# A change to a kernel

A Trainium2 kernel in raw Bass. Each change is traced through the code before it is run; then its result is given, and at the end why.

## The inputs

From the reference program:

~~~python
D_MODEL = 1024
BATCH = 1
SEQ = 256
DEPTH = 2
D_CONV = D_MODEL
CONV_GROUPS = 8
SHORT_CONV_K = 3
D_RNN = D_MODEL
RNN_HEADS = 4
RNN_HEAD_DIM = D_RNN // RNN_HEADS
RNN_CONV_K = 4
LRU_C = 8.0
N_BRANCH = 2
D_FF = 2816
D_IN = 3 * D_CONV + 2 * D_RNN + N_BRANCH * D_MODEL
SPLITS = (D_CONV, 2 * D_CONV, 3 * D_CONV, 3 * D_CONV + D_RNN, 3 * D_CONV + 2 * D_RNN)
ALPHA = (2.0 * DEPTH) ** 0.25
BETA = (8.0 * DEPTH) ** -0.25
LN_EPS = 1e-5
CTX_LEN = 256
GRID_W = 64
NORM_EPS = 1e-6
HY_WIDTH = 1024
HY_SHORT = 3
HY_EMB = 33
HY_BANDS = (HY_EMB - 1) // 2
HY_HIDDEN = 64
HY_TARGET = 1e-2
HY_SHORT_DECAY_PCT = 0.3
HY_LONG_DECAY_PCT = 1.5
ATT_HEADS = 8
ATT_KV_HEADS = 2
HEAD_DIM = 128
ATT_WIDTH = ATT_HEADS * HEAD_DIM
Q_BLOCK = 128
ROPE_THETA = 10000.0
EVEN_MIX = HY_WIDTH + ATT_WIDTH
EVEN_SPLITS = (3 * HY_WIDTH, HY_WIDTH, ATT_WIDTH, ATT_KV_HEADS * HEAD_DIM, ATT_KV_HEADS * HEAD_DIM, ATT_WIDTH)
EVEN_IN = sum(EVEN_SPLITS)
ML_HEADS = 8
ML_QK = 128
ML_V = 256
def setup_inputs(seed=0):
    out = dict(first_inputs(seed))
    for name, value in second_inputs(seed + 1).items():
        if name != "x":
            out[name + "_2"] = value
    return out
def setup_inputs(seed=0):
    import zlib
    import numpy as np
    out = dict(_drawn_inputs(seed))
    spreads = {}
    factors = {'b_merge': 4.488,
     'rc_b': 3.362,
     'rg_b': 8.0,
     'g_pre_2': 3.146,
     'g_post_2': 3.855,
     'e_conv_b_2': 5.447,
     'e_filt_freq_2': 8.0,
     'e_q_norm_2': 8.0,
     'e_k_norm_2': 8.0,
     'o_conv_b_2': 60.568,
     'o_head_norm_2': 23.979}
    for name, (base, spread) in spreads.items():
        noise = np.random.default_rng([zlib.crc32(name.encode()), seed]).standard_normal(out[name].shape)
        drawn = base * np.exp(spread * noise) if base else spread * noise
        out[name] = jnp.asarray(drawn.astype(out[name].dtype))
    for name, factor in factors.items():
        out[name] = (out[name] * factor).astype(out[name].dtype)
    return out
~~~

## The kernel

This version passes the check below. Parts that the changes do not touch are left out, as marked.

~~~python
from contextlib import ExitStack
import concourse.bass as bass
import numpy as np
from concourse import mybir
F32 = mybir.dt.float32
I32 = mybir.dt.int32
F32R = mybir.dt.float32r
ACT = mybir.ActivationFunctionType
ALU = mybir.AluOpType
P = 128
D = 1024
KT = D // P
SEQ = 256
# ... lines 14 to 33 left out
LCOL = {}
# ... lines 35 to 39 left out
LCOLS = _at
# ... lines 41 to 44 left out
ROWS = 2 * SEQ
GRID_W = 64
# ... lines 47 to 51 left out
ML_HEADS, ML_V = 8, 256
# ... lines 53 to 87 left out
def number_blocks():
    block, half, n, h = {}, {}, 0, 0
# ... lines 90 to 108 left out
    slot, before, after, last = {}, {}, {}, {}
# ... lines 110 to 152 left out
        if place in MOD_GROUPS:
# ... lines 154 to 201 left out
def plan_banks():
    segments = {
# ... lines 204 to 219 left out
        "ml": (ML_HEADS, in_turn(("q", 0), ("k", 1), ("v", 0, 2), ("v", 1, 3), ("o", 0), ("z", 1), ("mb", 4),
# ... lines 221 to 232 left out
def build(nc, weights, mods, cols, lnrows, consts, cols2, hy_consts, filt, gate_w, ctx_rows, x, out):
    plan = plan_banks()
    n_blocks = weights.shape[0]
    with ExitStack() as ctx:
# ... lines 237 to 242 left out
        def place(name, shape, dt=F32, offset=None):
            if offset is None:
                offset = at[0]
                at[0] += -(-4 * int(np.prod(shape[1:])) // 32) * 32
            return nc.alloc_sbuf_tensor_at(name, shape, dt, offset=offset)
# ... lines 248 to 280 left out
        arena_at = at[0]
        arena = place("arena", [P, (SBUF_END - arena_at) // 32 * 8])
        x2_hi = place("x2_hi", [P, KT, ROWS], F32R, xt_at)
        xt = place("xt", [P, KT, ROWS], F32, arena_at)
        x2_lo = place("x2_lo", [P, KT, ROWS], F32R, arena_at)
        gt_hi = place("gt_hi", [P, FT, SEQ], F32R, arena_at)
        gt_lo = place("gt_lo", [P, FT, SEQ], F32R, arena_at + 4 * FT * SEQ)
        top = [0]
        def part(n, *dims):
            view = arena[:, top[0]:top[0] + n]
            top[0] += n
            if len(dims) == 2:
                view = view.rearrange("p (a b) -> p a b", a=dims[0])
            return view
        top[0] = 2 * FT * SEQ
        warm = arena[:, 0:512]
        sg = part(1024, 2, 512)
        top[0] = 0
        c_sb = part(512, 2, SEQ)
        ctmp = part(1024, 4, SEQ)
        ut_at, ut = arena_at + 4 * top[0], part(2048, KT, SEQ)
        xct_at, xct = arena_at + 4 * top[0], part(2048, KT, SEQ)
        th_i_at, th_i = arena_at + 4 * top[0], part(2048, KT, SEQ)
        th_r_at, th_r = arena_at + 4 * top[0], part(2048, KT, SEQ)
        a_t_at, a_t = arena_at + 4 * top[0], part(2048, KT, SEQ)
        gy_at, gy = arena_at + 4 * top[0], part(2048, KT, SEQ)
        th_g_at, th_g = arena_at + 4 * top[0], part(4096, 2 * KT, SEQ)
        ut_hi = place("ut_hi", [P, KT, SEQ], F32R, arena_at + 4 * top[0])
# ... lines 309 to 314 left out
        mt_hi = place("mt_hi", [P, KT, SEQ], F32R, th_r_at)
        mt_lo = place("mt_lo", [P, KT, SEQ], F32R, xct_at)
        second = KT * ROWS
        top[0] = second
        mixt_at, mixt = arena_at + 4 * top[0], part(2 * KT * ROWS, 2 * KT, ROWS)
        heads_at = top[0]
# ... lines 321 to 323 left out
        tail = top[0]
        prod = part(8 * P).rearrange("p (c k w n) -> p c k w n", c=2, k=2, w=2)
        unfolded = part(2 * SEQ, 2, SEQ)
        top[0] = heads_at
        window = part(2 * D, 2, D)
        f_abs = window
        filt_sb = place("filt_sb", [P, FILTCOLS], F32, arena_at + 4 * top[0])
        f_mag = part(2 * D, 2, D)
        top[0] = FT * SEQ * 2
        sin_out, sin_in = ([part(SEQ) for _ in range(2)] for _ in range(2))
        mod_at = (SBUF_END - arena_at) // 32 * 8 - 512
        mod_rows = arena[0:98, mod_at:mod_at + 2 * P].rearrange("p (m n) -> p m n", m=2)
        mod_w = [arena[:, at_:at_ + BLK].rearrange("p (k n) -> p k n", k=KT)
                 for at_ in (2 * FT * SEQ + 1024, 2 * FT * SEQ + 1024 + BLK)]
# ... lines 338 to 342 left out
        mixt_hi = place("mixt_hi", [P, 2 * KT, ROWS], F32R, xt_at)
        mixt_lo = place("mixt_lo", [P, 2 * KT, ROWS], F32R, mixt_at)
        top[0] = second + KT * ROWS
        pad = part(3 * 2 * (SEQ + 2)).rearrange("p (c w n) -> p c w n", c=3, w=2)
        conved = part(3 * ROWS, 3, ROWS)
        hy_g = part(ROWS)
        assert top[0] <= heads_at
        hy_gt = place("hy_gt", [P, 4, P], F32, cv_at)
        z512 = z[:].rearrange("p r (h n) -> p (r h) n", h=2)
        top[0] = heads_at
        k_t = part(KV_HEADS * ROWS, KV_HEADS, ROWS)
        v_sb = part(4 * 256, 4, 256)
        q_sb = part(2 * ROWS, 2, ROWS)
        p_sb = part(2 * ROWS, 2, ROWS)
        q_sq = z512[:, 3, :]
        pt_sb = part(6 * SEQ, 6, SEQ)
        th_a = part(2 * ROWS, 2, ROWS)
# ... lines 360 to 365 left out
        twice = [slice(HY_HIDDEN * j, HY_HIDDEN * (j + 1)) for j in range(2)]
        hy_w3 = [filt_sb[rows_, SEQ + 2 * HY_HIDDEN:FILTCOLS - 4] for rows_ in twice]
        hyf = filt_sb[:, FILTCOLS - 4:FILTCOLS]
        top[0] = second
        mt2_at, mt2 = arena_at + 4 * top[0], part(2 * KT * SEQ, 2 * KT, SEQ)
        mt2_lo = place("mt2_lo", [P, 2 * KT, SEQ], F32R, mt2_at)
        g_at = arena_at + 4 * top[0]
        g_i, g_b, g_c, g_m, g_t, g_u = (part(ROWS) for _ in range(6))
        hi_parts = ((6, g_at), (4, bcast_at + 4 * D), (4, cv_at), (2, z_at + 4 * 3 * 512))
# ... lines 375 to 387 left out
        assert top[0] >= heads_at
        dec_at, dec = arena_at + 4 * top[0], part(2 * 4 * SEQ).rearrange("p (d k t) -> p d k t", d=2, k=4)
        gw = place("gw", [P, KT, P], F32, dec_at)
        gw_lo = place("gw_lo", [P, KT, P], F32R, dec_at)
        gw_hi = place("gw_hi", [P, KT, P], F32R, dec_at + 4 * KT * P)
# ... lines 393 to 400 stand in the diff
        z_ml = part(2 * SEQ, 2, SEQ)
        den = part(32)
        banks = ctx.enter_context(nc.psum_tensor("banks", [P, 8, 512], F32))
        yacc = banks[:, 4:8, :].rearrange("p (r h) n -> p r (h n)", r=RT)
        wt_in = [sem(f"wt_in{s}") for s in range(RING)]
        full = [sem(f"full{b}") for b in range(8)]
        free = [sem(f"free{b}") for b in range(8)]
# ... lines 408 to 424 left out
        m_done = sem("m_done")
        names = ("ctx_in", "hy_in", "gw_in", "cond_done", "unfolded", "mod_a", "mod_b", "var_done", "dev_done", "ssq_done", "gain_done", "gcol_done",
                 "sin_in", "sin_out", "f_done", "abs_in", "abs_out", "conv_done", "copied", "th_done", "hg_in",
                 "prod_done", "mix_done", "sq_done", "root2", "kn_done", "k_done", "qg_done", "rope_done", "row_ok",
# ... lines 429 to 435 stand in the diff
        out_done = sem("out_done")
        block = ctx.enter_context(nc.Block())
        def uses_before(i, key):
            if key[0] == "layer":
                bank, n, _ = plan["layer", i][key[1:]]
                return bank, n
            bank, n, per = plan[key[0]][key[1:]]
# ... lines 443 to 458 left out
        def norm_col(name, l, n, k):
            at_ = l * LCOLS + LCOL[name] + 8 * n + k
            return colsb[:, at_:at_ + 1]
# ... lines 462 to 490 left out
        def second_used(eng, h):
# ... lines 492 to 504 left out
            elif kind == "qkv":
                filled(eng, rest[0], "ml", *(("k",), ("v", 1))[side])
            else:
                filled(eng, rest[0], "ml", "oz"[side])
# ... lines 509 to 531 left out
        def _(sp):
# ... lines 533 to 546 left out
            for r in range(RT):
                for half in range(2):
                    cols_ = slice(half * 512, (half + 1) * 512)
                    sp.wait_ge(S2["out_ready"], 2 * r + half + 1)
                    sp.dma_start(out[:, r * P:(r + 1) * P, cols_].rearrange("o p d -> p (o d)"), xrow[:, r, cols_])\
# ... lines 552 to 554 left out
        def _(pool):
# ... lines 556 to 571 left out
            def load_rows(l, n):
                if 3 * l + n:
                    pool.wait_ge(S2["rows_ok"], 3 * l + n)
# ... lines 575 to 609 left out
        def _(pe):
# ... lines 611 to 744 left out
            def rows(l, n, src_hi, src_lo, kind, *key, halves, depth, ready, between=None):
                def products(h, r, u, low):
                    _, hi, lo = half_views(h)
                    half, k = (u0[h] + u) // depth, (u0[h] + u) % depth
# ... lines 749 to 753 left out
                    if low and k == depth - 1:
                        mm.then_inc(full[4 + 2 * r + half], 1)
# ... lines 756 to 785 left out
            def filters(q):
# ... lines 787 to 798 left out
                elif q in (4, 5):
                    t = q - 4
                    pe.wait_ge(S2["sin_out"], 2)
                    for c in range(4):
                        b = use("f3", t, c)
                        group(banks[:, b, :], [(sin_out[1][twice[c % 2], t * P:(t + 1) * P],
                                                hy_w3[c % 2][:, c * 512:(c + 1) * 512])],
                              done=b)
# ... lines 807 to 825 left out
            def group(out, pairs, done=None):
                for n, (lhs, rhs) in enumerate(pairs):
                    mm = nc.tensor.matmul(out, lhs, rhs, start=n == 0, stop=n == len(pairs) - 1)
                if done is not None:
                    mm.then_inc(full[done], 1)
                return mm
# ... lines 832 to 875 left out
            def tile_t(out, h, t, cols_n=ROWS, c0=0, ready=None):
                _, hi, lo = half_views(h)
                part_, cols_ = slice(t * P, (t + 1) * P), slice(c0, c0 + cols_n)
# ... lines 879 to 908 left out
            def turn_all(src):
                for r in range(4):
                    pe.wait_ge(S2[("row_act", "row_dve")[r % 2]], r // 2 + 1)
# ... lines 912 to 917 left out
            def turn_segment(w):
                for r in range(2):
                    pe.wait_ge(S2[("row_act", "row_dve")[r]], 2 + w + 1)
# ... lines 921 to 1037 left out
            def out_half(seg, kind, j, side, s_hi, s_lo, tiles, key, ready):
# ... lines 1039 to 1043 left out
                def products(r, u, low):
                    k = k0 + u
                    rows_ = slice(r * P, (r + 1) * P)
                    out_ = banks[:, plan[seg]["y", *key(h, r)][0], :]
# ... lines 1048 to 1052 left out
                if last:
# ... lines 1054 to 1056 left out
                    for r in range(tiles):
# ... lines 1058 to 1060 left out
                        mm.then_inc(full[plan[seg]["y", *key(h, r)][0]], 1)
# ... lines 1062 to 1074 left out
            def even_half(j, side):
                out_half("even_y", "ey", j, side, lambda k, rows_: mixt_hi[:, k, rows_],
                         lambda k, rows_: mixt_lo[:, k, rows_], 4, lambda h, r: (h, r),
                         lambda k: pe.wait_ge(S2["mix_split"], k + 1))
# ... lines 1079 to 1083 left out
            for t in range(2):
                pe.wait_ge(S2["sq_done"], t + 1)
                b = take(pe, 0, "kv", "kss", t)
                group(banks[:, b, :], [(ones, th_a[:, t, :])], done=b)
# ... lines 1088 to 1090 left out
            for t in range(2):
                pe.wait_ge(S2["kn_done"], t + 1)
                b = take(pe, 0, "kv", "kr", t)
                group(banks[:, b, 0:SEQ], [(perm, k_t[:, t, 0:SEQ])], done=b)
# ... lines 1095 to 1122 left out
            pe.wait_ge(S2["gw_split"], 1)
            def gate_columns(b, w):
                cols_ = slice(w * SEQ, (w + 1) * SEQ)
                out = banks[:, b, cols_]
                for k in range(KT):
                    if k % 2 == 0:
                        pe.wait_ge(S2["x2_hi"], KT + 4 * w + k // 2 + 1)
                    nc.tensor.matmul(out, gw_hi[:, k, :], x2_hi[:, k, cols_], start=k == 0, stop=False)
                    nc.tensor.matmul(out, gw_lo[:, k, :], x2_hi[:, k, cols_], start=False, stop=False)
                for k in range(KT):
                    if k % 2 == 0:
                        pe.wait_ge(S2["x2_split"], KT + 4 * w + k // 2 + 1)
                    mm = nc.tensor.matmul(out, gw_hi[:, k, :], x2_lo[:, k, cols_], start=False, stop=k == KT - 1)
                return mm
            def queries(i):
                b = take(pe, i, "ml", "q")
                tile_t(banks[:, b, 0:SEQ], HALF_OF[DEPTH, "qkv", i, 0], 0, SEQ).then_inc(full[b], 1)
            def keys(i):
                b = take(pe, i, "ml", "k")
                tile_t(banks[:, b, :], HALF_OF[DEPTH, "qkv", i, 0], 1).then_inc(full[b], 1)
            def value_tile(i, r):
                b = take(pe, i, "ml", "v", r // 2) if r % 2 == 0 else plan["ml"]["v", r // 2][0]
# ... lines 1145 to 1147 left out
            def output_gates(i):
                b = take(pe, i, "ml", "o")
                for r in range(RT):
                    mm = tile_r(banks[:, b, r * ML_V:(r + 1) * ML_V], HALF_OF[DEPTH, "oz", i, 0], r)
                mm.then_inc(full[b], 1)
                b = take(pe, i, "ml", "z")
# ... lines 1154 to 1159 left out
            keys_bank, first_keys = take(pe, 0, "ml", "k"), HALF_OF[DEPTH, "qkv", 0, 0]
# ... lines 1161 to 1164 left out
            tile_t(banks[:, keys_bank, SEQ:ROWS], first_keys, 1, SEQ, SEQ).then_inc(full[keys_bank], 1)
# ... lines 1166 to 1189 left out
            def odd_half(j, side):
                out_half("odd_y", "oy", j, side, lambda k, rows_: mt2_hi[k // 2][:, k % 2, rows_],
                         lambda k, rows_: mt2_lo[:, k, rows_], RT, lambda h, r: (r, h),
                         lambda k: pe.wait_ge(S2["mt_split"], k // 2 + 1))
            for i in range(ML_HEADS):
                if i:
                    output_gates(i)
                b = take(pe, i, "ml", "mb")
# ... lines 1198 to 1202 left out
                for half in range(2):
                    b = take(pe, i, "ml", "s", half)
                    for j in range(2):
                        kt = 2 * (1 - half) + j
                        mm = group(banks[:, b, j * SEQ:(j + 1) * SEQ], [(k_ml[:, kt * P:(kt + 1) * P], q_ml[:])])
                    mm.then_inc(full[b], 1)
                if i + 1 < ML_HEADS:
# ... lines 1210 to 1213 left out
                    for h in range(2):
                        gain_rows(take(pe, 0, "tail", "gg", h), 1, 0, h)
                    odd_half(0, 0)
                released(pe, i, "ml", "v", 0)
                released(pe, i, "ml", "v", 1)
                for d in range(2):
                    pe.wait_ge(S2["pml_done"], 4 * i + 2 * d + 2)
# ... lines 1221 to 1229 stand in the diff
                else:
                    odd_half(0, 1)
                    odd_half(1, 0)
                pe.wait_ge(S2["hn_done"], 2 * i + 2)
                b = take(pe, i, "ml", "t")
# ... lines 1235 to 1242 left out
        def _(act):
# ... lines 1244 to 1296 left out
            def copy(dst, src, then=None, func=ACT.Copy, **kw):
                x = nc.scalar.activation(dst, src, func, **kw)
                if then is not None:
                    x.then_inc(then, 1)
# ... lines 1301 to 1408 left out
            def dev_copy(dst, var, n):
                act.wait_ge(S2["root_in"], n)
# ... lines 1411 to 1434 left out
            act.wait_ge(S2["root_x"], 1)
# ... lines 1436 to 1456 left out
            for i in range(KT):
# ... lines 1458 to 1475 left out
                copy(unfolded[:, 0, :], banks[:, b, SEQ:ROWS])
# ... lines 1477 to 1504 left out
            def weights_exp(h, rows_):
                for r in rows_:
                    act.wait_ge(S2["p_done"], 4 * h + r + 1)
                    b = plan["heads"]["s", r][0]
                    n = ROWS if r < RT else SEQ
# ... lines 1510 to 1556 left out
            for j in range(3):
                for side in range(0 if j else 1, 2):
                    after(DEPTH, "ey", j, side)
                if j == 1:
                    act.wait_ge(S2["gw_in"], 16)
                    copy(gw_hi[:], gw[:], S2["gw_hi"])
# ... lines 1563 to 1574 left out
            act.wait_ge(S2["root_x"], 2)
            copy(yrow[:, 0, :], xrow[:, 0, :], S2["row_act"], scale=rs[:, 6:7])
            act.wait_ge(S2["gain_done"], 2)
            def segment(w):
                cols_ = slice(w * SEQ, (w + 1) * SEQ)
                for q in range(4):
                    if q % 2 == 0:
                        b = filled(act, 0, "odd", "pre", w, q)
                        for k in (2 * q, 2 * q + 1):
                            x = A.activation(xt[:, k, cols_], banks[:, b, (k % 2) * SEQ:(k % 2 + 1) * SEQ], ACT.Identity,
# ... lines 1585 to 1589 left out
                    copy(x2_hi[:, 2 * q:2 * q + 2, cols_], xt[:, 2 * q:2 * q + 2, cols_], S2["x2_hi"])
# ... lines 1591 to 1594 left out
            act.wait_ge(S2["root_x"], 3)
            copy(yrow[:, 2, :], xrow[:, 2, :], S2["row_act"], scale=rs[:, 30:31])
# ... lines 1597 to 1605 left out
            def ml_in(i):
                b = filled(act, i, "ml", "q")
                act.wait_ge(S2["qk_conv"], i + 1)
                copy(q_pad[:, 1:1 + SEQ], banks[:, b, 0:SEQ], free[b])
                b = filled(act, i, "ml", "k")
                copy(k_pad[:, :, 1:1 + SEQ], banks[:, b, :].rearrange("p (w n) -> p w n", w=2), free[b])
                if i == 0:
                    b = filled(act, 0, "odd", "gq")
                    copy(g_b[0:32, 0:SEQ], banks[0:32, b, SEQ:ROWS])
                    copy(g_b[0:32, SEQ:ROWS], banks[0:32, b, 0:SEQ])
                    copy(g_b[32:64, :], banks[32:64, b, :])
                    A.drain().then_inc(S2["gate_rows"], 1)
                    act.sem_inc(free[b], 1)
                    ml_silu(0)
# ... lines 1620 to 1626 stand in the diff
                copy(z512[:, 0, 0:SEQ], q_ml[:], None, ACT.Tanh, scale=0.5)
                copy(z512[:, 1, :], k_ml[:], S2["qk_th"], ACT.Tanh, scale=0.5)
            def ml_gates(i):
                b = filled(act, i, "ml", "o")
                copy(o_ml[:].rearrange("p a b -> p (a b)"), banks[:, b, :], free[b], ACT.Tanh, scale=0.5)
                if i < ML_HEADS - 1:
                    after(DEPTH, "oz", i, 0)
                if i == 0:
                    act.wait_ge(S2["gate_ab"], 2)
                    copy(g_u[0:64, 0:SEQ], g_u[0:64, SEQ:ROWS], S2["em_in"], ACT.Exp, scale=-1.0)
                b = filled(act, i, "ml", "z")
                copy(z_ml[:].rearrange("p a b -> p (a b)"), banks[:, b, :], S2["ml_th"], ACT.Tanh, scale=0.5)
            def mix_rounded(i):
                act.wait_ge(S2["t_done"], 2 * i + 2)
                copy(mt2_hi[i], mt2[:, 2 * i:2 * i + 2, :], S2["mt_hi"])
            for i in range(ML_HEADS):
# ... lines 1643 to 1652 left out
                if i == ML_HEADS - 1:
                    after(DEPTH, "oz", i, 0)
                b = filled(act, i, "ml", "mb")
# ... lines 1656 to 1658 left out
                for d in range(2):
                    mb = banks[:, b, d * SEQ:(d + 1) * SEQ]
                    for kt in range(2):
                        copy(dec[:, d, kt, :], mb, None, ACT.Exp, scale=-1.0, bias=ml_c[:, MLC + 4 * d + kt:MLC + 4 * d + kt + 1])
                    kt, r = (0, 1) if d == 0 else (1, 0)
                    copy(dec[:, d, 2 + kt, r * P:(r + 1) * P], banks[:, b, d * SEQ + r * P:d * SEQ + (r + 1) * P], None,
                         ACT.Exp, scale=-1.0, bias=ml_c[:, MLC + 4 * d + 2 + kt:MLC + 4 * d + 3 + kt])
                for d in range(2):
                    for r in range(2):
# ... lines 1668 to 1673 stand in the diff
                for d in range(2):
                    for r in range(RT):
                        b = filled(act, i, "ml", "n", d, r)
                        copy(den[:, 2 * d + r:2 * d + r + 1], banks[:, b, ML_V:ML_V + 1], S2["den_in"])
                act.wait_ge(S2["ml_ss_in"], i + 1)
                for r in range(RT):
                    copy(p_ml[:, 0, 0, :], h_ml[:, r, :], S2["ml_ss"], ACT.Square, accum_out=den[:, 16 + r:17 + r])
                    A.drain()
            for j in range(3):
                for side in range(2):
                    after(DEPTH, "oy", j, side)
                if j == 0:
                    mix_rounded(ML_HEADS - 1)
# ... lines 1687 to 1693 left out
        def _(dve):
            v = nc.vector
            def features_lo(l, n, split):
                for b in range(4):
                    dve.wait_ge(x_hi_done, 8 * split + 2 * b + 2)
                    x = banks[:, b, :]
                    if l is not None:
                        x = z512[:, b, :]
                        for k in (2 * b, 2 * b + 1):
                            half = slice((k % 2) * SEQ, (k % 2 + 1) * SEQ)
                            v.tensor_scalar(x[:, half], banks[:, b, half], norm_col("ln_g", l, n, k),
                                            norm_col("ln_b", l, n, k), ALU.mult, ALU.add)
                        v.drain()
                    v.tensor_tensor(x_lo[:, 2 * b:2 * b + 2, :].rearrange("p k n -> p (k n)"), x,
                                    x_hi[:, 2 * b:2 * b + 2, :].rearrange("p k n -> p (k n)").bitcast(F32),
                                    ALU.subtract).then_inc(free[b], 1)
            def flat(t):
                return t.rearrange("p a b -> p (a b)")
            def mod_add(group):
                b = filled(dve, *mod_key("mcol", group))
                for i, m in enumerate(MOD_SETS[group]):
# ... lines 1715 to 1729 left out
            def sine_angle(n, key):
# ... lines 1731 to 1737 left out
                v.tensor_scalar(w_, w_, MAGIC, None, ALU.subtract)
                for part_ in TWO_PI_PARTS:
                    v.drain()
                    v.scalar_tensor_tensor(u, w_, -part_, u, ALU.mult, ALU.add)
                v.drain()
                v.tensor_scalar(u, u, PI_BELOW, -PI_BELOW, ALU.min, ALU.max).then_inc(S2["sin_in"], 1)
            def filters(q):
# ... lines 1745 to 1748 left out
                elif q in (4, 5):
                    t = q - 4
                    for c in range(4):
                        b = filled(dve, DEPTH - 1, "layer", "f3", t, c)
                        cols_ = slice((c % 2) * 512, (c % 2 + 1) * 512)
                        dst = (f_sum, window)[c // 2]
                        v.tensor_tensor(dst[:, t, cols_], window[:, t, cols_], banks[:, b, :], ALU.mult)\
                            .then_inc(free[b], 1)
                elif q == 6:
# ... lines 1758 to 1760 left out
                    v.tensor_tensor(flat(f_dif[:]), flat(f_sum[:]), flat(window[:]), ALU.subtract)
# ... lines 1762 to 1772 left out
            def weights_lo(h):
                dve.wait_ge(w_hi_done, h + 1)
                raw, hi, lo = half_views(h)
                v.tensor_tensor(lo, raw, hi.bitcast(F32), ALU.subtract).then_inc(w_lo_done, 1)
# ... lines 1777 to 1792 left out
            def row_sum(l, n, r, half, alpha):
                cols_ = slice(half * 512, (half + 1) * 512)
                b = filled(dve, l, "layer", "y", n, r, half)
                v.scalar_tensor_tensor(z[:, r, cols_], xrow[:, r, cols_], alpha, banks[:, b, :], ALU.mult, ALU.add)\
                    .then_inc(free[b], 1)
                v.drain()
                v.bn_stats(stats[:, r, half, :], z[:, r, cols_])
# ... lines 1800 to 1802 left out
            def norm(l, n, alpha, eps):
                for r in range(RT):
# ... lines 1805 to 1813 left out
                    if (l, n) != (DEPTH - 1, 2):
# ... lines 1815 to 1821 left out
                        if r == 0:
                            v.tensor_scalar(xrow[:, r, :], z[:, r, :], mv[:, r, 0:1], y, ALU.subtract, ALU.mult)                                .then_inc(norm_done, 1)
                        else:
                            for half in range(2):
                                cols_ = slice(half * 512, (half + 1) * 512)
                                v.tensor_scalar(xrow[:, r, cols_], z[:, r, cols_], mv[:, r, 0:1], y, ALU.subtract,
# ... lines 1828 to 1831 left out
                    halves = [slice(half * 512, (half + 1) * 512) for half in range(2)]
                    def centred(c0, n_cols):
                        cols_ = slice(c0, c0 + n_cols)
                        v.scalar_tensor_tensor(xrow[:, r, cols_], z[:, r, cols_], mv[:, r, 0:1], bcast[:, 0, cols_],
                                               ALU.subtract, ALU.mult)
# ... lines 1837 to 1846 left out
                    for cols_ in halves:
                        x = v.scalar_tensor_tensor(xrow[:, r, cols_], xrow[:, r, cols_], y, bcast[:, 1, cols_],
# ... lines 1849 to 1853 left out
            def row_gained(l, n, r, step):
# ... lines 1855 to 1859 left out
                if r + step == 2:
                    x.then_inc(S2["rows_ok"], 1)
                    v.drain()
            def ffn(l, f):
                for j in range(FJ):
# ... lines 1865 to 1876 left out
                    v.tensor_tensor(lo, s, hi.bitcast(F32), ALU.subtract).then_inc(free[b], 1)
# ... lines 1878 to 1936 left out
            for l in range(DEPTH):
# ... lines 1938 to 1945 left out
                for h in range(HEADS):
                    two = slice(2 * h, 2 * h + 2)
# ... lines 1948 to 1974 left out
                    split(xc_hi[:, two, :], xc_lo[:, two, :], xct[:, two, :]).then_inc(xc_done, 1)
# ... lines 1976 to 1982 left out
                    split(ut_hi[:, two, :], ut_lo[:, two, :], ut[:, two, :]).then_inc(S2["ut_done"], 1)
# ... lines 1984 to 1986 left out
                for h in range(HEADS):
# ... lines 1988 to 1991 left out
                    two = slice(2 * h, 2 * h + 2)
# ... lines 1993 to 2031 left out
                for q in range(2):
                    for side in range(2):
                        b = filled(dve, l, "layer", "or", q, side)
                        k = 4 * q + 2 * side
                        two = slice(k, k + 2)
# ... lines 2037 to 2042 left out
                        split(mt_hi[:, two, :], mt_lo[:, two, :], mt[:, two, :]).then_inc(m_done, 1)
# ... lines 2044 to 2057 left out
            def root_of(y, v_, d, u, n):
                v.tensor_scalar(u, v_, -0.5, None, ALU.mult)
                v.drain().then_inc(S2["root_in"], 1)
                dve.wait_ge(S2["root_out"], n)
# ... lines 2062 to 2088 left out
            v.drain().then_inc(S2["root_x"], 1)
            for r in (1, 3):
                v.tensor_scalar(erow[:, r, :], xrow[:, r, :], rs[:, 28 + r:29 + r], None, ALU.mult)\
                    .then_inc(S2["row_dve"], 1)
# ... lines 2093 to 2199 left out
            def weights_max(h, rows_):
                for r in rows_:
                    b = filled(dve, h, "heads", "s", r)
                    n = ROWS if r < RT else SEQ
# ... lines 2204 to 2208 left out
            def weights_scale(h, rows_):
                for r in rows_:
                    n = ROWS if r < RT else SEQ
# ... lines 2212 to 2226 left out
            def mix_split(*tiles):
                for k in tiles:
                    dve.wait_ge(S2["mix_hi"], k + 1)
                    v.tensor_tensor(mixt_lo[:, k, :], mixt[:, k, :], mixt_hi[:, k, :].bitcast(F32), ALU.subtract)\
                        .then_inc(S2["mix_split"], 1)
# ... lines 2232 to 2237 left out
            for t in range(2):
                dve.wait_ge(S2["root2"], t + 1)
                b = plan["kv"]["kss", t][0]
# ... lines 2241 to 2270 left out
            mix_split(0, 1, 2, 3)
            weights_max(h, (2, 3))
            weights_scale(h, (2, 3))
            mix_split(4, 5, 6, 7)
            after(DEPTH, "qg", h // 2, 1)
            mix_split(*range(KT, 2 * KT - 1))
            after(DEPTH, "ey", 0, 0)
            head_out(h)
            mix_split(2 * KT - 1)
            def gained(seg, h, tiles, key, layer):
                for r in range(tiles):
                    b = plan[seg]["y", *key(h, r)][0]
# ... lines 2283 to 2285 left out
            def post(seg, tiles, key, layer):
                for p in range(tiles // 2):
                    for r in (2 * p, 2 * p + 1):
                        b = plan[seg]["y", *key(1, r)][0]
# ... lines 2290 to 2295 left out
                    for r in (2 * p, 2 * p + 1):
                        for h in range(2):
                            dve.sem_inc(free[plan[seg]["y", *key(h, r)][0]], 1)
                    v.tensor_scalar(mean, mean, 1.0 / D, 4 * NORM_EPS, ALU.mult, ALU.add)
                    if p:
# ... lines 2301 to 2304 left out
                        v.drain().then_inc(S2["root_x"], 1)
                        v.tensor_scalar(yrow[:, 1, :], xrow[:, 1, :], rs[:, 7:8], None, ALU.mult)\
                            .then_inc(S2["row_dve"], 1)
# ... lines 2308 to 2314 left out
            for j in range(3):
                for side in range(0 if j else 1, 2):
                    after(DEPTH, "ey", j, side)
                if j == 1:
                    dve.wait_ge(S2["gw_hi"], 1)
                    v.tensor_tensor(gw_lo[:], gw[:], gw_hi[:].bitcast(F32), ALU.subtract).then_inc(S2["gw_split"], 1)
# ... lines 2321 to 2323 left out
            def segment(w):
                cols_ = slice(w * SEQ, (w + 1) * SEQ)
                for q in (1, 3):
                    b = filled(dve, 0, "odd", "pre", w, q)
                    for k in (2 * q, 2 * q + 1):
                        x = v.tensor_scalar(xt[:, k, cols_], banks[:, b, (k % 2) * SEQ:(k % 2 + 1) * SEQ],
                                            gain[:, 1, k, w:w + 1], mod[:, 1, k, w:w + 1], ALU.mult, ALU.add)
                    x.then_inc(free[b], 1)
                for q in range(4):
                    dve.wait_ge(S2["x2_hi"], KT + 4 * w + q + 1)
                    ks = slice(2 * q, 2 * q + 2)
                    v.tensor_tensor(x2_lo[:, ks, cols_], xt[:, ks, cols_], x2_hi[:, ks, cols_].bitcast(F32),
                                    ALU.subtract).then_inc(S2["x2_split"], 1)
# ... lines 2337 to 2343 left out
            G = slice(0, 64)
# ... lines 2345 to 2347 left out
            v.tensor_scalar(rs[:, 26:28], rs[:, 2:4], 1.0 / D, NORM_EPS, ALU.mult, ALU.add)
            v.drain()
            root(rs[:, 30:32], rs[:, 26:28], rs[:, 14:16], rs[:, 10:12])
            v.drain().then_inc(S2["root_x"], 1)
# ... lines 2352 to 2358 stand in the diff
            below = g_u[:, 0:64].rearrange("p (r d h) -> p r d h", r=4, d=2)
            v.tensor_scalar(below, raw, 0.0, None, ALU.min)
            v.tensor_scalar(ratio, raw, 0.0, None, ALU.max).then_inc(free[b], 1)
            v.drain()
            v.tensor_tensor(neg, below, ratio, ALU.subtract)
# ... lines 2364 to 2382 left out
            v.tensor_tensor(g_pad[:, :, :, 0:ML_HEADS], below, series, ALU.subtract)
            v.drain().then_inc(S2["gate_log"], 1)
            weights_lo(HALF_OF[DEPTH, "oz", 0, 0])
            def qk_conv(i):
                v.tensor_copy(ml_c[:, 0:MLC], c2[:, i * MLC + C2["ml"]:(i + 1) * MLC + C2["ml"]])
# ... lines 2388 to 2390 left out
                released(dve, i, "ml", "q")
                released(dve, i, "ml", "k")
# ... lines 2393 to 2409 left out
            for p0, p1, to, at_c, n in ((0, 32, 0, SEQ, SEQ), (0, 32, SEQ, 0, SEQ), (32, 64, 0, 0, ROWS)):
                v.tensor_tensor(g_c[p0:p1, to:to + n], g_all[p0:p1, at_c:at_c + n], g_b[p0:p1, to:to + n], ALU.subtract)
# ... lines 2412 to 2417 left out
            for p0, p1, c0 in ((0, 32, SEQ), (32, 64, 0)):
                v.tensor_tensor(g_u[p0:p1, SEQ:ROWS], g_b[p0:p1, c0:c0 + SEQ], g_m[p0:p1, c0:c0 + SEQ], ALU.add)
# ... lines 2420 to 2423 left out
            def head_gates(i):
                mc = ml_c[:, MLC:MLC + 8].rearrange("p (d k) -> p d k", d=2)
                v.tensor_copy(mc[:, 0, :], c4[:, 0, :, i:i + 1].squeeze(2))
                v.tensor_copy(mc[:, 1, 0:2], c4[:, 1, 2:4, i:i + 1].squeeze(2))
# ... lines 2428 to 2433 stand in the diff
                v.tensor_tensor(mt2_lo[:, tiles, :], mt2[:, tiles, :], mt2_hi[i].bitcast(F32), ALU.subtract)\
                    .then_inc(S2["mt_split"], 1)
            for i in range(ML_HEADS):
                if i:
# ... lines 2438 to 2441 left out
                v.drain().then_inc(S2["qk_done"], 1)
                if i < ML_HEADS - 1:
                    after(DEPTH, "qkv", i, 1)
                if i == 0:
# ... lines 2446 to 2451 stand in the diff
                v.scalar_tensor_tensor(flat(z_ml[:]), flat(z_ml[:]), 1.0, banks[:, b, :], ALU.add, ALU.mult)\
                    .then_inc(free[b], 1)
                b = filled(dve, i, "ml", "mb")
                mb = banks[:, b, :].rearrange("p (d r n) -> p d r n", d=2, r=2)
# ... lines 2456 to 2459 left out
                if i == ML_HEADS - 1:
                    after(DEPTH, "qkv", i, 1)
                bs = [filled(dve, i, "ml", "s", half) for half in range(2)]
                for d in range(2):
                    dve.wait_ge(S2["dec_done"], i * 2 + d + 1)
                    for half in range(2):
                        x = v.scalar_tensor_tensor(p_ml[:, d, 2 * half:2 * half + 2, :].rearrange("p k t -> p (k t)"),
# ... lines 2467 to 2476 stand in the diff
                    mt_split(i - 1)
                dve.wait_ge(S2["den_in"], i * 4 + 4)
                v.scalar_tensor_tensor(den[:, 4:8], den[:, 0:4], -1.0, den[:, 0:4], ALU.mult, ALU.max)
                v.drain()
# ... lines 2481 to 2484 left out
                for r in range(RT):
                    b = plan["ml"]["n", 0, r][0]
                    v.tensor_scalar(h_ml[:, r, :], banks[:, b, 0:ML_V], den[:, 8 + r:9 + r], None, ALU.mult)\
                        .then_inc(free[b], 1)
                v.drain()
                for r in range(RT):
                    b = plan["ml"]["n", 1, r][0]
                    v.scalar_tensor_tensor(h_ml[:, r, :], banks[:, b, 0:ML_V], den[:, 10 + r:11 + r], h_ml[:, r, :],
# ... lines 2493 to 2497 left out
                v.tensor_scalar(den[:, 20:22], den[:, 16:18], 1.0 / ML_V, 4 * NORM_EPS, ALU.mult, ALU.add)
                v.drain()
                rsqrt(den[:, 22:24], den[:, 20:22], den[:, 24:26])
                for r in range(RT):
                    v.tensor_scalar(h_ml[:, r, :], h_ml[:, r, :], den[:, 22 + r:23 + r], None, ALU.mult)\
                        .then_inc(S2["hn_done"], 1)
# ... lines 2504 to 2509 stand in the diff
                for t in range(2):
                    v.scalar_tensor_tensor(flat(mt2)[:, i * 2 * SEQ + t * SEQ:i * 2 * SEQ + (t + 1) * SEQ],
                                           banks[:, b, t * SEQ:(t + 1) * SEQ], ml_c[:, 8 + t:9 + t], z_ml[:, t, :],
# ... lines 2513 to 2518 stand in the diff
                for side in range(2):
                    after(DEPTH, "oy", j, side)
                if j == 1:
                    gained("odd_y", 0, RT, lambda h, r: (r, h), 1)
            for r in range(RT):
# ... lines 2524 to 2528 left out
                v.tensor_tensor(yrow[:, r, 512:1024], banks[:, plan["odd_y"]["y", r, 1][0], :], bcast[:, 0, 512:1024],
# ... lines 2530 to 2539 left out
                for half in range(2):
                    cols_ = slice(half * 512, (half + 1) * 512)
                    v.scalar_tensor_tensor(xrow[:, r, cols_], yrow[:, r, cols_], y, xrow[:, r, cols_], ALU.mult,
                                           ALU.add).then_inc(S2["out_ready"], 1)
# ... lines 2544 to 2581 left out
def second_blocks(i):
# ... lines 2583 to 2600 left out
    for h in range(ML_HEADS):
# ... lines 2602 to 2606 left out
def second_columns(i):
# ... lines 2608 to 2617 left out
    ml = []
    for h in range(ML_HEADS):
        for base in (0, D):
            s = slice(base + P * h, base + P * (h + 1))
            ml += [i["o_conv_w_2"][0][j, s] for j in range(3)] + [i["o_conv_b_2"][0][s]]
        ml += [i["o_head_norm_2"][0][256 * h + P * t:256 * h + P * (t + 1)] for t in range(2)]
    parts.append(np.stack(ml, 1))
    gb = np.zeros((P, 1), np.float32)
    for g in range(4):
        p0 = 32 * (g // 2) + 64 * (g % 2)
        gb[p0:p0 + ML_HEADS, 0] = i["o_gate_b_2"][0][ML_HEADS * g:ML_HEADS * (g + 1)]
    parts.append(gb)
    return np.concatenate(parts, 1)
def gate_weights(i):
    w = np.zeros((D, 2, 64), np.float32)
    for g in range(4):
        c0 = 32 * (g // 2)
        w[:, g % 2, c0:c0 + ML_HEADS] = i["o_w_in_2"][0][:, 8 * D + ML_HEADS * g:8 * D + ML_HEADS * (g + 1)]
    return np.ascontiguousarray(w.reshape(KT, P, 2, 64).transpose(1, 0, 2, 3).reshape(P, -1))
def filter_weights(i):
# ... lines 2638 to 2647 left out
    for j, name in enumerate(("e_filt_b1_2", "e_filt_b2_2", "e_filt_freq_2")):
        out[:, FILTCOLS - 4 + j] = i[name][0]
    return out
def resident_constants():
# ... lines 2652 to 2662 left out
    rows_, cols_ = (pos // GRID_W).astype(f32), (pos % GRID_W).astype(f32)
    ang = np.concatenate([np.tile(inv[:, None] * p_[None, :], (2, 1)) for p_ in (rows_, cols_)], 0).astype(f32)
# ... lines 2665 to 2705 left out
~~~

## The check

Each version is built for the chip and then run in the instruction-level simulator with its race detector on. The run must end, and the outputs must be finite and agree with the reference within bounds. A version can fail by a data race, a semaphore race, a deadlock, NaN or inf, wrong values, a read of memory that it has not written, or a refusal by the build. The simulator fills memory that was never written with NaN and refuses most reads of bytes that still belong to an earlier tile.

## Change 1, to the kernel above

~~~diff
--- before.py
+++ after.py
@@ -393,8 +393,12 @@
         yrow = arena[:, top[0]:top[0] + 4 * D].rearrange("p (r n) -> p r n", r=4)
         q_ml = part(SEQ)
         k_ml = part(ROWS)
-        v_ml = part(4 * (ML_V + 1), 4, ML_V + 1)
+        v_hi = place("v_hi", [P, 4, ML_V + 2], F32R, arena_at + 4 * top[0])
+        part(4 * (ML_V + 2))
+        v_lo = place("v_lo", [P, 4, ML_V], F32R, g_at + 4 * 4 * ROWS)
+        p_hi = place("p_hi", [P, 2, 4, SEQ], F32R, dec_at)
         dmask = part(2 * SEQ, 2, SEQ)
+        p_lo = place("p_lo", [P, 2, 4, SEQ], F32R, arena_at + 4 * top[0])
         p_ml = part(2 * 4 * SEQ).rearrange("p (d k t) -> p d k t", d=2, k=4)
         o_ml = part(RT * ML_V, RT, ML_V)
         h_ml = part(RT * ML_V, RT, ML_V)
@@ -429,7 +433,7 @@
                  "p_done", "pn_done", "post_ss", "post_done", "gates_done", "rows_done", "qk_conv", "qk_th",
                  "qk_done", "dm_done", "dec_done", "pml_done", "den_in", "ml_th", "ml_ss_in", "ml_ss", "hn_done",
                  "ut_done", "gate_exp", "gate_ab", "gate_in", "gate_log", "gate_rows", "dec_zero", "ct_in", "em_in", "t_done", "even_free", "x2_hi", "x2_split", "mix_hi",
-                 "mix_split", "root_x", "row_act", "row_dve", "gw_hi", "gw_split", "mt_hi", "mt_split", "out_ready", "rows_ok", "root_in", "root_out")
+                 "mix_split", "root_x", "row_act", "row_dve", "gw_hi", "gw_split", "mt_hi", "mt_split", "out_ready", "rows_ok", "root_in", "root_out", "p_raw", "p_hi", "v_hi")
         S2 = {name: sem(name) for name in names}
         sp_exp = sem("sp_exp")
         sp_abs = sem("sp_abs")
@@ -1221,9 +1225,16 @@
                     for r in range(RT):
                         b = take(pe, i, "ml", "n", d, r)
                         own = [2 + j for j in range(2) if (j <= r if d == 0 else j >= r)]
-                        group(banks[:, b, 0:ML_V + 1],
-                              [(p_ml[:, d, kt, r * P:(r + 1) * P], v_ml[:, (kt + 2) % 4, :]) for kt in [0, 1] + own],
-                              done=b)
+                        cols_ = slice(r * P, (r + 1) * P)
+                        for kt in [0, 1] + own:
+                            at_ = (kt + 2) % 4
+                            nc.tensor.matmul(banks[:, b, 0:ML_V + 2], p_hi[:, d, kt, cols_], v_hi[:, at_, :],
+                                             start=kt == 0, stop=False)
+                            nc.tensor.matmul(banks[:, b, 0:ML_V], p_hi[:, d, kt, cols_], v_lo[:, at_, :],
+                                             start=False, stop=False)
+                            mm = nc.tensor.matmul(banks[:, b, 0:ML_V + 2], p_lo[:, d, kt, cols_], v_hi[:, at_, :],
+                                                  start=False, stop=kt == own[-1])
+                        mm.then_inc(full[b], 1)
                 if i + 1 < ML_HEADS:
                     for r in range(4):
                         value_tile(i + 1, r)
@@ -1620,7 +1631,7 @@
                 after(DEPTH, "qkv", i, 0)
                 for t in range(2):
                     b = filled(act, i, "ml", "v", t)
-                    copy(v_ml[:, 2 * t:2 * t + 2, 0:ML_V], banks[:, b, :].rearrange("p (w n) -> p w n", w=2), free[b])
+                    copy(v_hi[:, 2 * t:2 * t + 2, 0:ML_V], banks[:, b, :].rearrange("p (w n) -> p w n", w=2), S2["v_hi"])
                 after(DEPTH, "qkv", i, 1)
             def ml_silu(i):
                 act.wait_ge(S2["copied"], i + 1)
@@ -1668,6 +1679,11 @@
                         x = A.activation(dec[:, d, 2 + r, r * P:(r + 1) * P], dmask[:, d, r * P:(r + 1) * P], ACT.Exp,
                                          scale=-1.0, bias=ml_c[:, MLC + 4 * d + 2 + r:MLC + 4 * d + 3 + r])
                     A.drain().then_inc(S2["dec_done"], 1)
+                for d in range(2):
+                    for half in range(2):
+                        act.wait_ge(S2["p_raw"], 4 * i + 2 * d + half + 1)
+                        two = slice(2 * half, 2 * half + 2)
+                        copy(p_hi[:, d, two, :], p_ml[:, d, two, :], S2["p_hi"])
                 after(DEPTH, "oz", i, 1)
                 if i:
                     mix_rounded(i - 1)
@@ -2352,7 +2368,9 @@
             v.tensor_scalar(yrow[:, 3, :], xrow[:, 3, :], rs[:, 31:32], None, ALU.mult).then_inc(S2["row_dve"], 1)
             after(DEPTH, "ey", 3, 1)
             segment(1)
-            v.memset(v_ml[:, :, ML_V:ML_V + 1], 1.0)
+            v.memset(v_hi[:, :, ML_V:ML_V + 2].bitcast(F32), 1.0)
+            v.drain()
+            v.tensor_copy(v_hi[:, :, ML_V:ML_V + 2], v_hi[:, :, ML_V:ML_V + 2].bitcast(F32))
             b = filled(dve, 0, "odd", "gr")
             raw = banks[:, b, :].rearrange("p (r g d h) -> p r g d h", r=4, g=2, d=2)[:, :, 1, :, 0:ML_HEADS]
             neg, y, ratio, square, series = g_row
@@ -2428,6 +2446,11 @@
                 v.tensor_copy(mc[:, 1, 2:4], c4[:, 1, 0:2, i:i + 1].squeeze(2))
                 v.tensor_copy(ml_c[:, MLC + 8:MLC + 12].rearrange("p (d r) -> p d r", d=2),
                               e4[:, :, :, i:i + 1].squeeze(3))
+            def values_lo(i, t):
+                dve.wait_ge(S2["v_hi"], 2 * i + t + 1)
+                b = plan["ml"]["v", t][0]
+                v.tensor_tensor(v_lo[:, 2 * t:2 * t + 2, :], banks[:, b, :].rearrange("p (w n) -> p w n", w=2),
+                                v_hi[:, 2 * t:2 * t + 2, 0:ML_V].bitcast(F32), ALU.subtract).then_inc(free[b], 1)
             def mt_split(i):
                 dve.wait_ge(S2["mt_hi"], i + 1)
                 tiles = slice(2 * i, 2 * i + 2)
@@ -2446,6 +2469,8 @@
                     released(dve, 0, "odd", "ct")
                     released(dve, 0, "odd", "em")
                     head_gates(0)
+                    values_lo(0, 0)
+                    values_lo(0, 1)
                     v.drain()
                 dve.wait_ge(S2["ml_th"], i + 1)
                 b = plan["ml"]["z",][0]
@@ -2467,10 +2492,16 @@
                                                    banks[:, bs[half], :], 0.25 * HD ** -0.5,
                                                    dec[:, d, 2 * half:2 * half + 2, :].rearrange("p k t -> p (k t)"),
                                                    ALU.mult, ALU.mult)
-                        x.then_inc(S2["pml_done"], 1)
+                        x.then_inc(S2["p_raw"], 1)
                 v.drain()
                 for bb in (plan["ml"]["mb",][0], *bs):
                     dve.sem_inc(free[bb], 1)
+                for d in range(2):
+                    for half in range(2):
+                        dve.wait_ge(S2["p_hi"], 4 * i + 2 * d + half + 1)
+                        two = slice(2 * half, 2 * half + 2)
+                        v.tensor_tensor(p_lo[:, d, two, :], p_ml[:, d, two, :], p_hi[:, d, two, :].bitcast(F32),
+                                        ALU.subtract).then_inc(S2["pml_done"], 1)
                 for side in range(2):
                     after(DEPTH, "oz", i, side)
                 if i:
@@ -2504,6 +2535,7 @@
                 v.drain()
                 if i + 1 < ML_HEADS:
                     after(DEPTH, "qkv", i + 1, 0)
+                    values_lo(i + 1, 0)
                 else:
                     after(DEPTH, "oy", 0, 0)
                 b = filled(dve, i, "ml", "t")
@@ -2513,6 +2545,8 @@
                                            ALU.mult, ALU.mult).then_inc(S2["t_done"], 1)
                 v.drain()
                 dve.sem_inc(free[b], 1)
+                if i + 1 < ML_HEADS:
+                    values_lo(i + 1, 1)
             after(DEPTH, "oy", 0, 1)
             mt_split(ML_HEADS - 1)
             for j in (1, 2):
~~~

### Trace

1. The diff, hunk by hunk.
- Allocation: `v_ml` goes. `v_hi` [P,4,258] F32R takes its place. `v_lo` [P,4,256] F32R sits at `g_at + 4*4*ROWS`, `p_hi` [P,2,4,256] at `dec_at`, and `p_lo` at the address of `p_ml`.
- Semaphores: `p_raw`, `p_hi` and `v_hi` are added.
- PE: three matmuls per `kt` into the "n" bank, on columns 0:258, 0:256 and 0:258.
- ACT `ml_in`: the copy writes `v_hi` and increments `S2["v_hi"]` instead of `free[b]`.
- ACT head loop: four copies `p_ml` to `p_hi`, waiting on `p_raw`.
- DVE: the ones columns of `v_hi` are set by a memset, a drain and an in-place copy.
- DVE: `values_lo` is defined, called twice for head 0, and called once each in two places for head i+1.
- DVE: the products increment `p_raw`; the new `p_lo` subtractions increment `pml_done`.

2. Layout. `g_i, g_b, g_c, g_m, g_t, g_u` are 512 words each from `g_at`. Byte offset 4·4·512 = 8192 is word 2048, the start of `g_t`. `v_lo` is 1024 words, so it covers `g_t` and `g_u` exactly. `p_hi` is 2048 words, the size of `dec`; `p_lo` matches `p_ml`. The arena grows by 4 words (1032 against 1028), so no space sum is needed.

3. Is `g_u` dead before `values_lo(0, 1)` overwrites it? ACT's head-0 `copy(g_u[0:64, 0:SEQ], g_u[0:64, SEQ:ROWS], S2["em_in"], ...)` is the last printed user. DVE first passes `released(dve, 0, "odd", "ct")` and `released(dve, 0, "odd", "em")`. The producers of those banks and the definitions of `c4` and `e4` are left out. If `e4` were a view of `g_u`, `head_gates` for later heads would read `v_lo` bytes; the printed lines do not show that.

4. Is the `p_hi` write over `dec` ordered after DVE's reads of `dec`? Head 0: DVE runs four products (d,half) = (0,0), (0,1), (1,0), (1,1), each reading `dec[:, d, 2*half:2*half+2]` and raising `p_raw` to 1, 2, 3, 4. ACT waits for `4*i + 2*d + half + 1` = 1..4 and writes the same slice only. Head 3 waits for 13..16, head 7 for 29..32. ACT's own Exp writes precede `A.drain().then_inc(S2["dec_done"], 1)`. Closed by the `p_raw` wait.

5. `p_lo` in place. DVE waits for `p_hi` ≥ 1..4 (29..32 at head 7), so ACT has finished reading that slice of `p_ml`; the `v.drain()` after the products covers DVE's own writes. `pml_done` still rises by 4 per head, and PE's `4*i + 2*d + 2` gives 2 and 4 at head 0, 30 and 32 at head 7. The counts agree.

6. Does head i+1 overwrite `p_hi` or `p_lo` under PE's reads? ACT's next Exp into `dec` follows `filled(act, i, "ml", "n", d, r)` for all four groups, and `mm.then_inc(full[b], 1)` is on the last matmul of each. The Trainium skill, "TensorE: Matmul & The Clock Gate", states that matmuls complete in program order. DVE's next products follow `den_in` ≥ 4i+4. DVE's reads of `p_hi` precede its `ml_ss_in` signal, which ACT awaits in the same head. No overlap remains here.

7. What does `dec` hold in blocks that the head does not rewrite? The printed ACT writes per direction are: kt 0 and 1 over all 256 columns; for d=0, kt=2 columns 128:256; for d=1, kt=3 columns 0:128; and the diagonals kt=2 columns 0:128 and kt=3 columns 128:256. Never written in the loop are (d=0, kt=3, 0:128) and (d=1, kt=2, 128:256). DVE's product reads them. A semaphore `dec_zero` suggests one zeroing, whose lines are left out. With zeros there, `p_ml` is 0, so `p_hi` writes 0 back and the next head again reads 0. PE skips these blocks anyway: `own` is [2] for d=0, r=0 and [3] for d=1, r=1. The values stay finite.

8. The name of those bytes is a separate question. From head 1 on, the last writer of the two blocks is `p_hi`, and DVE reads them as `dec`, a view of `arena`. Head 0: written as `dec` or earlier, read as `dec`. Head 1: d=0, half=1 reads `dec[:, 0, 2:4, :]`, of which kt=3 columns 0:128 were last written under `p_hi`. No printed line rewrites them through `arena`; lines 1643 to 1652 and 1656 to 1658 are left out. One semaphore named `dec_zero` and no printed per-head zeroing point to a single write. The simulator refuses such a DVE read of bytes that belong to another tile, so this read fails at head 1 on every schedule. The `gw`, `gw_lo` pair differs: each is fully written under its own name before being read, as are `p_hi`, `p_lo` and `p_ml`.

9. `v_hi`, `v_lo` and the "v" banks. `v_hi` rises by 2 per head; `values_lo(i, t)` waits for 2i+t+1, that is 1, 2 and finally 15, 16, so ACT has left the bank before DVE reads it. `free[b]` still rises once per use, and PE's `released(pe, i, "ml", "v", 0/1)` now covers both parts. For head i+1, `v_lo` is rewritten after `den_in` ≥ 4i+4, when PE's reads are done. ACT's rewrite of `v_hi` follows the fill by `value_tile(i + 1, r)`, which PE issues after the "n" groups.

10. Deadlock? `values_lo(i+1, 0)` stands before `filled(dve, i, "ml", "t")`. PE issues `value_tile(i + 1, r)` before the "t" work, and ACT reaches `ml_in(i+1)` after `ml_ss_in`, given earlier by DVE. At head 0, ACT's "v" copies need PE fills, `after(...)` and DVE signals such as `qk_conv` and `copied`, which DVE gives before `values_lo(0, 0)`. DVE's `p_hi` waits precede its "oz" splits, as ACT's copies precede `after(DEPTH, "oz", i, 1)`. The body of `after` is left out; the printed waits form no cycle.

11. PSUM and operands. `start=kt == 0` is on the widest matmul, 258 columns in one bank; columns 256 and 257 sum p_hi plus p_lo times 1.0, and `den` reads column 256. All operands are F32R, written by ACT or DVE. `values_lo` has one PSUM input. The ones columns are written under `v_hi` and drained. They lie in the `yrow` range (offset 768 of 4096 words), where `v_ml` lay; four more words per tensor fall in the same rows.

12. Weighing. Semaphore counts, bank hand-over and overwrite ordering close on printed lines. The open fault is step 8: DVE's product at head 1 reads two `dec` blocks last written as `p_hi`, certain if `dec` is zeroed once. The `g_u` overlap in step 3 is only possible. The forecast is a refused read of bytes held by another tile.

Verdict before the run: it reads memory that it has not written, or goes out of bounds (chance of passing: 40 in 100).

### Result

The version read memory that it had not written, or went out of bounds.

~~~text
RuntimeError: Attempt to read data for sbuf tensor arena_74 (id: 32) accessed memory that's potentially conflicting with
  - p_hi_104 (line 247, 
~~~

## Trying a fix

Step 8 found it: `arena_74` is read where `p_hi_104` was last written, likely the two `dec` blocks that step 7 lists. The message is cut after line 247, the allocator's return. A repair must zero both blocks again through `dec` for each later head.

~~~diff
--- before.py
+++ after.py
@@ -2503,4 +2503,8 @@
                         v.tensor_tensor(p_lo[:, d, two, :], p_ml[:, d, two, :], p_hi[:, d, two, :].bitcast(F32),
                                         ALU.subtract).then_inc(S2["pml_done"], 1)
+                if i + 1 < ML_HEADS:
+                    v.drain()
+                    v.memset(dec[:, 0, 3, 0:P], 0.0)
+                    v.memset(dec[:, 1, 2, P:2 * P], 0.0)
                 for side in range(2):
                     after(DEPTH, "oz", i, side)
~~~

Both blocks belong to the arena again before the next head's products, and later drains cover the memsets. DVE has waited for all four `p_hi` copies, PE never reads these blocks, and ACT's Exp writes miss them. No semaphore count or space total changes. The remaining risk is a fault hidden behind this one, chiefly an `e4` or `c4` view lying under `v_lo`, whose definitions are left out, or the accuracy of the split products. Chance of passing: 80 in 100.

The patched version passed the check.

The pass confirms that the refusal came from `dec` blocks left under `p_hi`. That `dec` is zeroed once is inferred from the name `dec_zero`; the lines that would do it are left out. If so, the memsets put back zeros that `p_hi` had already written: the values stay the same, and only the check goes quiet. "A repair must zero both blocks again" is too strong: keeping the `p_hi` copies and the `p_lo` subtractions off them would also serve. The change is kept whole; DVE gains a drain and two memsets for seven heads. The added drain was not tested alone, and the patched version was not run on a chip.

## Why change 1 failed

The rule is the simulator's: most reads of bytes that belong to another tile are refused, whatever values they hold. Before the change, no printed line of the head loop wrote another tensor over `dec`, so blocks written before the loop could be read by every head under their own name.

Likely only the checker objects: if those blocks hold zeros, as `dec_zero` suggests in left-out lines, `p_hi` writes zeros back.

The trace in hindsight. Step 8 decided it, on step 7's list of the two unwritten blocks. The counts recompute: `p_raw` 1..4, 13..16, 29..32; `v_hi` 15, 16; 1032 against 1028 words; offset 768.

Steps 7 and 8 guessed a single zeroing from the name `dec_zero`; the message shows only that some bytes read through the arena still belonged to `p_hi`, not that they held zeros. Step 2 says that the arena grows; its size is fixed by `SBUF_END`, and only the used part of it grows. Steps 3, 6 and 10 rested in part on left-out lines (`e4`, `ml_ss_in`, `after`). The patched version keeps `v_lo` over `g_t` and `g_u`, all the waits and the F32R operands, so those doubts close for the simulator.

To carry over. When a new tensor is placed over a buffer that a loop only partly rewrites, list the blocks the loop does not rewrite. Check whether the new tensor writes them and whether the next trip reads them under the old name.
